# A change to a kernel

A Trainium2 kernel in Tile. Each change is traced through the code before it is run; then its result is given, and at the end why.

## The inputs

From the reference program:

~~~python
D_MODEL = 1024
BATCH = 1
SEQ = 512
DEPTH = 2
N_EVEN = (DEPTH + 1) // 2
N_ODD = DEPTH // 2
EPS = 1e-6
GLA_HEADS = 4
GLA_DK = 64
GLA_DV = 128
GLA_RANK = 16
GLA_TAU = 16.0
GLA_CHUNK = 64
GLA_QK = GLA_HEADS * GLA_DK
GLA_V = GLA_HEADS * GLA_DV
SWA_HEADS = 8
SWA_KV_HEADS = 2
SWA_HEAD_DIM = 64
SWA_GROUP = SWA_HEADS // SWA_KV_HEADS
WINDOW = 128
SWA_BLOCK = 128
SWA_Q = SWA_HEADS * SWA_HEAD_DIM
SWA_KV = SWA_KV_HEADS * SWA_HEAD_DIM
N_BUCKETS = 32
MAX_DISTANCE = 128
IN_SPLITS = (GLA_QK, GLA_QK, GLA_V, GLA_V, GLA_RANK, SWA_Q, SWA_KV, SWA_KV)
IN_COLS = GLA_QK + GLA_QK + GLA_V + GLA_V + GLA_RANK + SWA_Q + SWA_KV + SWA_KV
MIX_OUT = GLA_V + SWA_Q
POOL_WINDOWS = (2, 4, 8, 16)
POOL_GROUP = D_MODEL // 4
D_FF = 4 * D_MODEL
kernel_name = "hybrid_gla_swa_pool_adaln"
_drawn_inputs = setup_inputs
def setup_inputs(seed: int = 0) -> dict:
    key = jax.random.key(seed)
    ks = jax.random.split(key, 17)
    f32 = jnp.float32
    nrm = lambda k, s: jax.random.normal(k, s, f32)
    return {
        "x": nrm(ks[0], (BATCH, SEQ, D_MODEL)),
        "c": nrm(ks[1], (BATCH, D_MODEL)),
        "norm_w": 1.0 + 0.05 * nrm(ks[2], (DEPTH, 2, D_MODEL)),
        "ada_w": nrm(ks[3], (DEPTH, 2, D_MODEL, 3 * D_MODEL)) * (0.5 * D_MODEL ** -0.5),
        "ada_b": 0.01 * nrm(ks[4], (DEPTH, 2, 3 * D_MODEL)),
        "attn_w_in": nrm(ks[5], (N_EVEN, D_MODEL, IN_COLS)) * D_MODEL ** -0.5,
        "gla_w_gate": nrm(ks[6], (N_EVEN, GLA_RANK, GLA_QK)) * GLA_RANK ** -0.5,
        "gla_b_gate": 0.1 * nrm(ks[7], (N_EVEN, GLA_QK)),
        "gla_norm_w": 1.0 + 0.05 * nrm(ks[8], (N_EVEN, GLA_DV)),
        "attn_sinks": 0.5 * nrm(ks[9], (N_EVEN, SWA_HEADS)),
        "attn_w_out": nrm(ks[10], (N_EVEN, MIX_OUT, D_MODEL)) * MIX_OUT ** -0.5,
        "rel_bias": 0.5 * nrm(ks[11], (N_BUCKETS, SWA_HEADS)),
        "pool_w": nrm(ks[12], (N_ODD, 4, POOL_GROUP, POOL_GROUP)) * POOL_GROUP ** -0.5,
        "pool_scale": 1.0 + 0.1 * nrm(ks[13], (N_ODD, D_MODEL)),
        "mlp_w1": nrm(ks[14], (DEPTH, D_MODEL, D_FF)) * D_MODEL ** -0.5,
        "mlp_w2": nrm(ks[15], (DEPTH, D_FF, D_MODEL)) * D_FF ** -0.5,
        "final_norm_w": 1.0 + 0.05 * nrm(ks[16], (D_MODEL,)),
    }
def setup_inputs(seed=0):
    import zlib
    import numpy as np
    out = dict(_drawn_inputs(seed))
    spreads = {}
    factors = {'gla_b_gate': 7.136,
     'gla_norm_w': 7.063,
     'attn_sinks': 8.0,
     'rel_bias': 2.931,
     'pool_scale': 3.237}
    for name, (base, spread) in spreads.items():
        noise = np.random.default_rng([zlib.crc32(name.encode()), seed]).standard_normal(out[name].shape)
        drawn = base * np.exp(spread * noise) if base else spread * noise
        out[name] = __import__('jax').numpy.asarray(drawn.astype(out[name].dtype))
    for name, factor in factors.items():
        out[name] = (out[name] * factor).astype(out[name].dtype)
    return out
~~~

## The kernel

This version passes the check below. Parts that the changes do not touch are left out, as marked.

~~~python
import math
from contextlib import ExitStack
import numpy as np
import concourse.bass as bass
import concourse.tile as tile
from concourse import mybir
from concourse.masks import make_identity
from concourse._compat import with_exitstack
F32 = mybir.dt.float32
F32R = mybir.dt.float32r
I32 = mybir.dt.int32
AF = mybir.ActivationFunctionType
ALU = mybir.AluOpType
AX = mybir.AxisListType
P = 128
T = 512
D = 1024
ND = D // P
NT = T // P
FF = 4096
FC = 512
NFC = FF // FC
EPS = 1e-6
LR = 384
RAW = 1024
HALF = T // 2
PAD = 16
# ... lines 28 to 43 left out
def _bands():
    bands = np.zeros((P, 4, HALF), np.float32)
    starts = np.zeros((P, 4, PAD), np.float32)
    for g in range(4):
        w = 2 << g
        for s in range(P):
            bands[s, g, s : s + w] = 1.0 / w
            bands[s, g, s] -= 1.0
            for t in range(s, w - 1):
                starts[s, g, t] = 1.0 / (t + 1) - 1.0 / w
    return bands, starts
class _InOrder:
    def __init__(self, tc, engine):
        self.tc, self.engine = tc, engine
    def __getattr__(self, name):
        f = getattr(self.engine, name)
        return lambda *args, **kw: self.tc.keep_in_program_order(f(*args, **kw))
@with_exitstack
def trunk(ctx: ExitStack, tc: tile.TileContext, ins, out):
    nc = tc.nc
    V, S, G, TE = nc.vector, nc.scalar, nc.gpsimd, nc.tensor
    PSUM = bass.MemoryType.PSUM
    const = ctx.enter_context(tc.tile_pool(name="const", bufs=1))
    xpool = ctx.enter_context(tc.tile_pool(name="xpool", bufs=1))
    h_a = ctx.enter_context(tc.tile_pool(name="h_a", bufs=1))
    wraw = ctx.enter_context(tc.tile_pool(name="wraw", bufs=4))
    wsplit = ctx.enter_context(tc.tile_pool(name="wsplit", bufs=4))
    work = ctx.enter_context(tc.tile_pool(name="work", bufs=2))
    ps_mm = ctx.enter_context(tc.tile_pool(name="ps_mm", bufs=3, space=PSUM))
    ps_sc = ctx.enter_context(tc.tile_pool(name="ps_sc", bufs=2, space=PSUM))
    ps_tp = ctx.enter_context(tc.tile_pool(name="ps_tp", bufs=1, space=PSUM))
    ps_po = ctx.enter_context(tc.tile_pool(name="ps_po", bufs=1, space=PSUM))
    ps_ad = ctx.enter_context(tc.tile_pool(name="ps_ad", bufs=1, space=PSUM))
    uid = [0]
    def nm(s):
        uid[0] += 1
        return f"{s}_{uid[0]}"
    def mm_ps():
        return ps_mm.tile([P, 512], F32, tag="mm", name=nm("mm"))
    def sc_ps():
        return ps_sc.tile([P, 512], F32, tag="sc", name=nm("sc"))
    def tp_ps():
        return ps_tp.tile([P, 512], F32, tag="tp", name=nm("tp"))
    def po_ps():
        return ps_po.tile([P, 512], F32, tag="po", name=nm("po"))
    def ad_ps():
        return ps_ad.tile([P, 512], F32, tag="ad", name=nm("ad"))
    def wk(tag, shape, dt=F32, bufs=None):
        kw = {} if bufs is None else {"bufs": bufs}
        return work.tile(list(shape), dt, tag=tag, name=nm(tag), **kw)
    HALVES = (slice(0, HALF), slice(HALF, T))
    Q = _InOrder(tc, nc.sync)
    c_sb = const.tile([P, ND], F32, name="c_sb")
    Q.dma_start(c_sb, ins["c"][0].rearrange("(p k) -> p k", p=P))
    first = ExitStack()
    fpool = first.enter_context(tc.tile_pool(name="first", bufs=1))
    big = lambda name: fpool.tile([P, D], F32, tag="big", name=nm(name), bufs=14)
    wv00 = ins["ada_w"][0, 0].rearrange("(p k) n -> p k n", p=P)
    def ada_loads(j0, nj):
        w = nj * P
        kt_ = 1024 // (2 * w)
        tiles = []
        for k0 in range(0, ND, kt_):
            rv = big("adaw").rearrange("p (s k n) -> p s k n", s=2, k=kt_)
            for s in range(2):
                c0 = 1024 * s + j0 * P
                Q.dma_start(rv[:, s], wv00[:, k0 : k0 + kt_, c0 : c0 + w])
            tiles.append(rv)
        return tiles
# ... lines 113 to 116 left out
    ident = const.tile([P, P], F32, name="ident")
# ... lines 118 to 125 left out
    inv_d = const.tile([P, P], F32, name="inv_d")
    G.memset(inv_d, 1.0 / D)
    inv_v = const.tile([P, P], F32, name="inv_v")
    G.memset(inv_v, 1.0 / P)
    one_col = const.tile([P, 63], F32, name="one_col")
    G.memset(one_col, 0.0)
    G.memset(one_col[:, 31:32], 1.0)
    eps = const.tile([P, 1], F32, name="eps")
    G.memset(eps, EPS)
    S.preload_act_table_set("natural_log_exp_and_others")
    sc = const.tile([P, ND], F32, name="sc")
    ec = const.tile([P, ND], F32, name="ec")
    S.activation(ec, c_sb, AF.Exp, scale=-1.0)
    V.tensor_scalar(ec, ec, 1.0, None, op0=ALU.add)
    V.reciprocal(ec, ec)
    V.tensor_tensor(sc, c_sb, ec, op=ALU.mult)
    cols_b = const.tile([P, 96], F32, name="cols_b")
    cols_n = const.tile([P, 32], F32, name="cols_n")
    tp = tp_ps()[:, 0:P]
    TE.transpose(tp, rows_b, ident)
    S.copy(cols_b, tp[:, 0:96])
    V.tensor_scalar(cols_n, tp[:, 96:P], -0.5, None, op0=ALU.mult)
    cols_v = const.tile([P, 11], F32, name="cols_v")
    tp = po_ps()
    TE.transpose(tp[:, 0:11], rows_v, ident[0:11, 0:11])
    S.copy(cols_v, tp[:, 0:11])
    V.tensor_scalar(cols_v[:, 8:9], cols_v[:, 8:9], -0.5, None, op0=ALU.mult)
    gnw = cols_v[:, 8:9]
    bgate = lambda j: cols_v[:, 9 + j : 10 + j]
    x = [xpool.tile([P, T], F32, name=f"x{j}") for j in range(ND)]
    sqsum = {}
    def add_square(j, hf, n_, fast=False):
        new, xj = (lambda: wk("acc", (P, T))[:, 0:HALF]) if fast else (lambda: wk("sq", (P, HALF))), x[j][:, HALVES[hf]]
        if n_ == 0:
            sqsum[hf] = [wk("sqsum", (P, HALF))]
        elif n_ == 1 and fast:
            sqsum[hf].append(pp.tile([P, HALF], F32, tag="sqsum2", name=nm("sqsum2")))
        i = n_ % len(sqsum[hf])
        if n_ < len(sqsum[hf]) and (n_ == 0 or fast):
            S.activation(sqsum[hf][i], xj, AF.Square)
        else:
            sq = new()
            S.activation(sq, xj, AF.Square)
            e = V if i == 1 or n_ == ND - 1 else G
            e.tensor_tensor(sqsum[hf][i], sqsum[hf][i], sq, op=ALU.add)
        if n_ == ND - 1 and fast:
            V.tensor_tensor(sqsum[hf][0], sqsum[hf][0], sqsum[hf][1], op=ALU.add)
    def rsqrt2(ms, y0, u):
        S.activation(y0, ms, AF.Ln, bias=eps)
        S.activation(y0, y0, AF.Exp, scale=-0.5)
        S.activation(u, y0, AF.Square)
        V.scalar_tensor_tensor(u, ms, EPS, u, op0=ALU.add, op1=ALU.mult)
        V.scalar_tensor_tensor(u, u, 3.0, y0, op0=ALU.subtract, op1=ALU.mult)
        return u
    def rstd(hf, cols=HALF):
        ps = ad_ps()[:, 0:cols]
        if cols == HALF:
            TE.matmul(ps, inv_d, sqsum[hf][0], start=True, stop=True)
        else:
            for b in range(cols):
                TE.matmul(ps[:, b : b + 1], sqsum[hf][0][:, b * P : (b + 1) * P], inv_d[:, 0:1], start=True, stop=True)
        return rsqrt2(ps, wk("rs_y", (P, HALF))[:, 0:cols], wk("rs_u", (P, HALF))[:, 0:cols])
    mods = {}
    for l in range(2):
        for s in range(2):
            mods[l, s] = (const.tile([P, 24], F32, name=f"mod{l}{s}"), const.tile([P, ND], F32, name=f"amul{l}{s}"))
    ada_rows = const.tile([P, P], F32, name="ada_rows")
    G.memset(ada_rows, 0.0)
    def ada_sum(accs, m_view, b_view, n):
        ada_bias(ada_cross(accs, n), m_view, b_view)
    def ada_bias(ps, m_view, b_view):
        if len(m_view.shape) == 3:
            ps = ps.rearrange("p (s j) -> p s j", s=2)
        V.tensor_tensor(m_view, ps, b_view, op=ALU.add)
    def ada_cross(accs, n):
        ps = ad_ps()[:, 0:n]
        for j in range(n):
            for i, acc in enumerate(accs):
                TE.matmul(ps[:, j : j + 1], acc(j), one_col[:, 31:32], start=i == 0, stop=i == len(accs) - 1)
        return ps
    def ada_acc(acc, rv, sk, first):
        if first:
            V.tensor_scalar(acc, rv, sk, None, op0=ALU.mult)
        else:
            V.scalar_tensor_tensor(acc, rv, sk, acc, op0=ALU.mult, op1=ALU.add)
    def ada_cols(l, s, c0, share=1):
        mod, am = mods[l, s]
        acc = wk("acc", (P, T))
        wv = ins["ada_w"][l, s].rearrange("(p k) n -> p k n", p=P)
        for k0 in range(0, ND, 2):
            rt = wraw.tile([P, RAW], F32, tag="raw", name=nm("adaw"))
            rv = rt.rearrange("p (k n) -> p k n", k=2)
            nc.sync.dma_start(rv, wv[:, k0 : k0 + 2, c0 : c0 + 512])
            if k0 < ND - 2 * share:
                for k in range(2):
                    ada_acc(acc, rv[:, k], sc[:, k0 + k : k0 + k + 1], k0 + k == 0)
            else:
                for k in range(2):
                    S.mul(rv[:, k], rv[:, k], sc[:, k0 + k : k0 + k + 1])
                G.tensor_tensor(rv[:, 0], rv[:, 0], rv[:, 1], op=ALU.add)
                G.tensor_tensor(acc, acc, rv[:, 0], op=ALU.add)
        n_, o = c0 // 512, 8 * (2 * l + s)
        r = o + n_
        ps = ad_ps()[:, 0:P]
        for j in range(4):
            TE.matmul(ps[32 * j : 32 * j + 32], one_col[:, 31 - r : 63 - r], acc[:, j * P : (j + 1) * P],
                      start=True, stop=True)
        V.tensor_tensor(ada_rows, ada_rows, ps, op=ALU.add)
        if n_ == 5 or n_ == 3 and l == 0:
            n0 = 4 if l == 0 and n_ == 5 else 0
            ps = ad_ps()[:, 0 : 4 * (n_ + 1 - n0)]
            TE.matmul(ps, ada_rows, ident.rearrange("p (j c) -> p c j", c=32)[:, o + n0 : r + 1], start=True, stop=True)
            b0 = (l * 2 + s) * 24
            V.tensor_tensor(mod[:, 4 * n0 : 4 * n_ + 4], ps, cols_b[:, b0 + 4 * n0 : b0 + 4 * n_ + 4], op=ALU.add)
            if n0 == 0:
                b0 = (l * 2 + s) * 8
                V.scalar_tensor_tensor(am, mod[:, 8:16], 1.0, cols_n[:, b0 : b0 + 8], op0=ALU.add, op1=ALU.mult)
    def new_h(pool):
        return ([pool.tile([P, T], F32R, tag=f"hh{j}", name=nm("hh")) for j in range(ND)],
                [pool.tile([P, T], F32R, tag=f"hl{j}", name=nm("hl")) for j in range(ND)])
    def make_h(l, s, h, j, ts, rs, mix=False):
        mod, am = mods[l, s]
        t = wk("ht", (P, HALF))
        hj, lj, shift, scale = h[0][j][:, ts], h[1][j][:, ts], mod[:, j : j + 1], am[:, j : j + 1]
        if mix and j % 2:
            V.tensor_tensor(t, x[j][:, ts], rs, op=ALU.mult)
            S.activation(hj, t, AF.Identity, bias=shift, scale=scale)
            S.activation(t, t, AF.Identity, bias=shift, scale=scale)
            G.tensor_tensor(lj, t, hj.bitcast(F32), op=ALU.subtract)
        else:
            V.scalar_tensor_tensor(t, x[j][:, ts], scale, rs, op0=ALU.mult, op1=ALU.mult)
            S.activation(hj, t, AF.Identity, bias=shift)
            V.scalar_tensor_tensor(lj, t, shift, hj.bitcast(F32), op0=ALU.add, op1=ALU.subtract)
    spare = []
    turn = [0]
    def load_w(src, a, b, parts=1, lo=V):
        n = a * b
        rt = wraw.tile([P, RAW], F32, tag="raw", name=nm("w"))
        if parts == 1:
            nc.sync.dma_start(rt[:, :n].rearrange("p (a b) -> p a b", a=a), src)
        else:
            dst = rt[:, :n].rearrange("p (a c b) -> p a c b", a=a, c=parts)
            for i in range(parts):
                nc.sync.dma_start(dst[:, :, i], src[:, :, i])
        pool = wsplit
        if spare:
            turn[0] += 1
            if turn[0] % 6 >= 4:
                pool = spare[0]
        th = pool.tile([P, RAW], F32R, tag="wh", name=nm("wh"))
        tl = pool.tile([P, RAW], F32R, tag="wl", name=nm("wl"))
        S.copy(th[:, :n], rt[:, :n])
        lo.tensor_tensor(tl[:, :n], rt[:, :n], th[:, :n].bitcast(F32), op=ALU.subtract)
        return (
            th[:, :n].rearrange("p (a b) -> p a b", a=a),
            tl[:, :n].rearrange("p (a b) -> p a b", a=a),
        )
    def mm3(ps, wh, wl, ah, al, start, stop):
        TE.matmul(ps, wh, ah, start=start, stop=False)
        TE.matmul(ps, wh, al, start=False, stop=False)
        TE.matmul(ps, wl, ah, start=False, stop=stop)
    def x_update(j, ps, g, ts=slice(0, T)):
        V.scalar_tensor_tensor(x[j][:, ts], ps, g, x[j][:, ts], op0=ALU.mult, op1=ALU.add)
    def down_halves(tiles, ah, al, g, ks, between, squares=True):
        for hf, ts in enumerate(HALVES):
            for j in range(ND):
# ... lines 292 to 307 left out
    V, S, G, TE = [_InOrder(tc, e) for e in (V, S, G, TE)]
    def w_loads(j0, nj):
        tiles = []
        for j in range(j0, j0 + nj):
            rt = big("w")
            Q.dma_start(rt[:, 0:768], w_in[:, j, 1552:2320])
            tiles.append(rt)
        return tiles
    def w_hi(raws):
        his = []
        for rt in raws:
            th = wsplit.tile([P, RAW], F32R, tag="wh", name=nm("wh"))
            S.copy(th[:, 0:768], rt[:, 0:768])
            his.append(th)
        return his
    def w_lo(raws, his):
        los = []
        for rt, th in zip(raws, his):
            tl = wsplit.tile([P, RAW], F32R, tag="wl", name=nm("wl"))
            G.tensor_tensor(tl[:, 0:768], rt[:, 0:768], th[:, 0:768].bitcast(F32), op=ALU.subtract)
            los.append(tl)
        return los
    def ada_on_dve(rvs, ks, acc, first):
        kt_ = ND // len(rvs)
        for k in ks:
            ada_acc(acc, rvs[k // kt_][:, :, k % kt_], sc[:, k : k + 1], first and k == ks[0])
    def ada_on_act(rvs, acc):
        for k in range(2):
            S.mul(rvs[0][:, :, k], rvs[0][:, :, k], sc[:, k : k + 1])
        G.tensor_tensor(acc, rvs[0][:, :, 0], rvs[0][:, :, 1], op=ALU.add)
    def ada_psum(nj, acc):
        return ada_cross([lambda j: acc[:, j // nj, j % nj * P : (j % nj + 1) * P]], 2 * nj)
    def ada_mod(j0, nj, ps):
        some = lambda t: t.rearrange("p (s j) -> p s j", s=2)[:, :, j0 : j0 + nj]
        ada_bias(ps, some(mod00[:, 0:16]), some(cols_b[:, 0:16]))
        js = slice(j0, j0 + nj)
        V.scalar_tensor_tensor(am00[:, js], mod00[:, 8 + j0 : 8 + j0 + nj], 1.0, cols_n[:, js],
                               op0=ALU.add, op1=ALU.mult)
    new_acc = lambda nj: wk("acc", (P, T))[:, : 2 * nj * P].rearrange("p (s n) -> p s n", s=2)
    acc = new_acc(1)
    ada_on_dve(ada_first, range(ND), acc, True)
    ss = fpool.tile([P, NT], F32, name="ss")
    sy = fpool.tile([P, NT], F32, name="sy")
# ... lines 351 to 353 left out
    def x_in(tb, js):
        for j in js:
            TE.transpose(tps[j][:, tb * P : (tb + 1) * P], xin[tb][:, j * P : (j + 1) * P], ident)
    def rs_bcast(tb):
        TE.matmul(rs00[:, tb * P : (tb + 1) * P], ss[:, tb : tb + 1].broadcast_to([P, P]), ident, start=True, stop=True)
    def x_copy(j, e):
        e(x[j], tps[j])
    def rms_of(t0, t1, between=None):
        s_, y_ = ss[:, t0:t1], sy[:, t0:t1]
        V.tensor_scalar(s_, s_, 1.0 / D, EPS, op0=ALU.mult, op1=ALU.add)
        S.activation(y_, s_, AF.Ln)
        S.activation(y_, y_, AF.Exp, scale=-0.5)
        if between:
            between()
        V.tensor_tensor(s_, s_, y_, op=ALU.mult)
        V.tensor_tensor(s_, s_, y_, op=ALU.mult)
        V.scalar_tensor_tensor(s_, s_, 3.0, y_, op0=ALU.subtract, op1=ALU.mult)
# ... lines 371 to 374 left out
        S.activation(sqx, xin[tb], AF.Square, accum_out=ss[:, tb : tb + 1])
# ... lines 376 to 384 left out
    def x_scaled(j):
        xr[j] = fpool.tile([P, T], F32, tag="xr", name=nm("xr"), bufs=4)
        V.tensor_tensor(xr[j], x[j], rs00, op=ALU.mult)
    def h_parts(j):
        S.activation(hh[j], xr[j], AF.Identity, bias=mod00[:, j : j + 1], scale=am00[:, j : j + 1])
        S.activation(xr[j], xr[j], AF.Identity, bias=mod00[:, j : j + 1], scale=am00[:, j : j + 1])
    def h_lo(j):
        G.tensor_tensor(hl[j], xr[j], hh[j].bitcast(F32), op=ALU.subtract)
# ... lines 393 to 395 left out
    def load_stage(i):
        if 0 < i < n:
            loads[i] = ada_loads(*stages[i])
        if i < n:
            raws[i] = w_loads(*stages[i])
    def qkv(i, k_):
        j0, nj = stages[i]
        his, los = parts[i]
        for j in range(j0, j0 + nj):
            w, a = ((his, hh), (los, hh), (his, hl))[k_]
            for c in range(6):
                TE.matmul(qkv_ps[c], w[j - j0][:, c * P : (c + 1) * P], a[j], start=j == 0 and k_ == 0,
                          stop=j == ND - 1 and k_ == 2)
# ... lines 409 to 413 left out
    def split_w(i):
        his = w_hi(raws[i])
        parts[i] = (his, w_lo(raws[i], his))
    def x_late(j):
        tps.append(ad_ps())
        for tb in range(NT):
            x_in(tb, (j,))
        x_copy(j, V.tensor_copy)
    split_w(0)
    x_copy(2, S.copy)
    for i, (j0, nj) in enumerate(stages):
# ... lines 425 to 427 left out
        if more:
            n0, nn = stages[i + 1]
            rvs = loads[i + 1]
            acc, acc2 = new_acc(nn), fpool.tile([P, T], F32, tag="acc2", name=nm("acc2"), bufs=2)
# ... lines 432 to 461 left out
    V, S, G, TE = nc.vector, nc.scalar, nc.gpsimd, nc.tensor
    first.close()
    with ExitStack() as st:
        gp_ = st.enter_context(tc.tile_pool(name="gla", bufs=1))
        gw = st.enter_context(tc.tile_pool(name="gla_w", bufs=2))
        swa_stack = ExitStack()
        sp = swa_stack.enter_context(tc.tile_pool(name="swa", bufs=1, side="right"))
        sw = swa_stack.enter_context(tc.tile_pool(name="swa_w", bufs=2, side="right"))
        relb = sp.tile([33, 8], F32, name="relb")
        V.memset(relb, -1e30)
        G.dma_start(relb[0:32], ins["rel_bias"])
        buck = sw.tile([P, T], F32, tag="pT", name="buck")[0:33, 0:LR]
        G.dma_start(buck, ins["bucket_rows"])
        sink_in = sp.tile([P, 8], F32, name="sink_in")
        G.dma_start(sink_in, ins["attn_sinks"][0].partition_broadcast(P))
        sink = sp.tile([P, 8], F32, name="sink")
# ... lines 478 to 480 left out
        wgate = gp_.tile([16, 256], F32, name="wgate")
        G.dma_start(wgate, ins["gla_w_gate"][0])
        caus = gp_.tile([P, 2, P], F32, name="caus")
        G.memset(caus, 1.0)
        G.affine_select(out=caus, in_=caus, compare_op=ALU.is_ge, fill=0.0, base=0,
                        pattern=[[0, 2], [1, P]], channel_multiplier=-1)
# ... lines 487 to 489 left out
        rb = sw.tile([P, T], F32, tag="pT", name="rb")[0:8, 0:LR]
# ... lines 491 to 493 left out
        bias = [sp.tile([P, 4, 256], F32, name=f"bias{i}") for i in range(2)]
# ... lines 495 to 499 left out
        q2 = [sp.tile([P, T], F32R, name=f"q2_{i}") for i in range(8)]
        kh = [sp.tile([P, T], F32R, name=f"kh{i}") for i in range(2)]
        kl = [sp.tile([P, T], F32R, name=f"kl{i}") for i in range(2)]
# ... lines 503 to 516 left out
        vT = sw.tile([P, T], F32, tag="pT", name="vT")
# ... lines 518 to 521 left out
        sv = sp.tile([P, NT, P], F32, name="sv")
        V.tensor_copy(sv.rearrange("p a b -> p (a b)"), tp)
        osw = [gp_.tile([P, T], F32, name=f"osw{i}") for i in range(4)]
        def swa(n, kv):
# ... lines 526 to 529 left out
            s_sb = sw.tile([P, 4, 256], F32, tag="s", name=nm("s"))
# ... lines 531 to 538 left out
            m = sw.tile([P, 4], F32, tag="m", name=nm("m"))
            V.tensor_reduce(m, s_sb[:, :, lo:], axis=AX.X, op=ALU.max)
            V.tensor_tensor(m, m, sink[:, hs], op=ALU.max)
            es = sw.tile([P, 4], F32, tag="es", name=nm("es"))
            V.tensor_tensor(es, sink[:, hs], m, op=ALU.subtract)
            V.tensor_scalar(m, m, -1.0, None, op0=ALU.mult)
            den = sw.tile([P, 4], F32, tag="den", name=nm("den"))
# ... lines 546 to 555 left out
            for kb in kbs:
# ... lines 557 to 559 left out
                pT = sw.tile([P, T], F32, tag="pT", name=nm("pT"))
# ... lines 561 to 566 left out
        def proj(tiles, c0, m=P):
            ps = mm_ps()
            for k in range(ND):
                wh, wl, kk = tiles[k]
                mm3(ps[0:m], wh[:, kk, c0 : c0 + m], wl[:, kk, c0 : c0 + m], hh[k], hl[k], k == 0, k == ND - 1)
            return ps
        def load_cols(c0, n, per):
            by = []
            for k0 in range(0, ND, per):
                wh, wl = load_w(w_in[:, k0 : k0 + per, c0 : c0 + n], per, n, lo=G)
                by += [(wh, wl, i) for i in range(per)]
            return by
        def load_w_pair(i):
            by = []
            for k0 in (0, 4):
                src = w_in[:, k0 : k0 + 4, 0:512].rearrange("p k (b n) -> p k b n", b=2)
                wh, wl = load_w(src[:, :, :, i * P : (i + 1) * P], 4, 256, 2, lo=G)
                by += [(wh, wl, ii) for ii in range(4)]
            return by
        b_ = [gp_.tile([P, T], F32, name=f"b{i}") for i in range(2)]
        qt = [gp_.tile([P, T], F32, name=f"gq{i}") for i in range(2)]
        kt = [gp_.tile([P, T], F32, name=f"gk{i}") for i in range(2)]
        dec = [gp_.tile([P, 8], F32, name=f"dec{i}") for i in range(2)]
        kn = gp_.tile([P, NT, 256], F32, name="kn")
        gv = [gp_.tile([P, T], F32, name=f"gv{i}") for i in range(NT)]
        wt = {}
        def gates():
            t = load_cols(1536, 16, 8)
            glr = gw.tile([P, T], F32, tag="gm", name="glr")[0:16]
            S.copy(glr, proj(t, 0, 16)[0:16])
            wt["qk", 0] = load_w_pair(0)
            for i in range(2):
                ps = mm_ps()
                TE.matmul(ps, wgate[:, i * P : (i + 1) * P], glr, start=True, stop=True)
                e = gw.tile([P, T], F32, tag="ga", name=nm("ga"))
                S.activation(e, ps, AF.Abs, bias=bgate(i))
                mn = gw.tile([P, T], F32, tag="gm", name=nm("gm"))
# ... lines 604 to 610 left out
        def q_block(i):
            e = gw.tile([P, T], F32, tag="ga", name=nm("ge"))
            S.activation(e, b_[i], AF.Exp, scale=1.0 / 16)
            V.scalar_tensor_tensor(qt[i], proj(wt["qk", i], 0), 0.125, e, op0=ALU.mult, op1=ALU.mult)
            bl = b_[i].rearrange("p (n c) -> p n c", c=64)[:, :, 63:64]
            S.activation(dec[i], bl.rearrange("p n c -> p (n c)"), AF.Exp, scale=1.0 / 16)
        def k_block(i):
            e = gw.tile([P, T], F32, tag="gm", name=nm("ge"))
            S.activation(e, b_[i], AF.Exp, scale=-1.0 / 16)
            V.tensor_tensor(kt[i], proj(wt["qk", i], P), e, op=ALU.mult)
            if i == 0:
                wt["qk", 1] = load_w_pair(1)
        def k_end(i):
            e = gw.tile([P, T], F32, tag="ga", name=nm("ke"))
            V.tensor_tensor(e.rearrange("p (n c) -> p n c", c=64), kt[i].rearrange("p (n c) -> p n c", c=64),
                            dec[i].unsqueeze(2).broadcast_to([P, 8, 64]), op=ALU.mult)
            tp = mm_ps()
            for tb in range(NT):
                TE.transpose(tp[:, tb * P : (tb + 1) * P], e[:, tb * P : (tb + 1) * P], ident)
            S.copy(kn[:, :, i * P : (i + 1) * P], tp.rearrange("p (a b) -> p a b", a=NT))
# ... lines 631 to 668 left out
        h_b = ctx.enter_context(tc.tile_pool(name="h_b", bufs=1, side="right"))
        lp = late.enter_context(tc.tile_pool(name="late", bufs=1, side="right"))
        lw = late.enter_context(tc.tile_pool(name="late_w", bufs=2, side="right"))
        gg = lp.tile([P, 4, T], F32, name="gg")
        def gg_block(i):
            if i == 0:
                wt["g", 1] = load_cols(1280, 256, 4)
            S.activation(gg[:, i % 2 * 2 + i // 2], proj(wt["g", i // 2], i % 2 * P), AF.Silu)
        oh, ol = new_h(h_a)
        carry = [None]
        def gla_intra(tb):
            ts_ = slice(tb * P, (tb + 1) * P)
            aT = lw.tile([P, 4, P], F32, tag="aT", name=nm("aT"))
            G.memset(aT, 0.0)
            for o in range(2):
                ps = sc_ps().rearrange("p (h i) -> p h i", h=4)
                for i in range(2):
                    TE.matmul(ps[:, i], kt[i][rows2[o], ts_], qt[i][rows2[o], ts_], start=True, stop=True)
                V.copy_predicated(aT[:, 2 * o : 2 * o + 2], caus.bitcast(I32), ps[:, 0:2])
            return aT
        def gla_state(tb):
            state = carry[0]
            states = [state]
            for cc in range(2):
# ... lines 693 to 701 left out
                new = gw.tile([P, 256], F32, tag="state", name=nm("state"), bufs=4)
# ... lines 703 to 713 left out
        def gla_out(tb, aT, inter):
            ts_ = slice(tb * P, (tb + 1) * P)
            on = lw.tile([P, T], F32, tag="on", name=nm("on"))
            sq = gw.tile([P, T], F32, tag="ga", name=nm("osq"))
# ... lines 718 to 733 left out
            rs = rsqrt2(pm, gw.tile([P, T], F32, tag="gm", name=nm("gy")), gw.tile([P, T], F32, tag="ga", name=nm("gu")))
# ... lines 735 to 743 left out
        def swa_out(jp):
            wh, wl = load_w(w_out[:, 4:8, jp * 256 : jp * 256 + 256], 4, 256, lo=G)
            for j in (2 * jp, 2 * jp + 1):
                ps = mm_ps()
                cs = slice(j % 2 * P, (j % 2 + 1) * P)
                for i in range(4):
                    mm3(ps, wh[:, i, cs], wl[:, i, cs], oh[4 + i], ol[4 + i], i == 0, i == 3)
                x_update(j, ps, mod00[:, 16 + j : 17 + j])
# ... lines 752 to 768 left out
        def h_half(hf):
            rs = rstd(hf)
            for j in range(ND):
                make_h(0, 1, h, j, HALVES[hf], rs)
        down_halves(tiles, lambda i: oh[i], lambda i: ol[i], mod00[:, 16:24], 4, h_half)
        late.close()
    gp = ctx.enter_context(tc.tile_pool(name="mlp", bufs=2))
    spare.append(ctx.enter_context(tc.tile_pool(name="wsplit2", bufs=2)))
    class Mlp:
        def __init__(self, l, h):
            self.h, self.gate = h, mods[l, 1][0][:, 16:24]
            self.w1 = ins["mlp_w1"][l].rearrange("(k p) f -> p k f", p=P)
            self.w2 = ins["mlp_w2"][l].rearrange("(f p) d -> p f d", p=P)
        def new_g(self):
            return (gp.tile([P, 4, T], F32R, tag="gh", name=nm("gh")), gp.tile([P, 4, T], F32R, tag="gl", name=nm("gl")))
        def act(self, g, f, ts, ps):
            gh, gl = g
            r = gp.tile([P, T], F32, tag="r", name=nm("r"))[:, 0 : ts.stop - ts.start]
            S.activation(r, ps, AF.Relu)
            S.activation(gh[:, f, ts], r, AF.Square)
            V.tensor_tensor(r, r, r, op=ALU.mult)
            V.tensor_tensor(gl[:, f, ts], r, gh[:, f, ts].bitcast(F32), op=ALU.subtract)
        def load_first(self, lo):
            self.gs = [self.new_g(), self.new_g()]
            self.first = {(fp, k0): load_w(self.w1[:, k0 : k0 + 4, 256 * fp : 256 * fp + 256], 4, 256, lo=lo)
                          for fp in range(3) for k0 in (0, 4)}
        def up_part(self, ps, f, k, ts):
            (hh, hl), (wh, wl) = self.h, self.first[f // 2, k // 4 * 4]
            cs = slice(f % 2 * P, (f % 2 + 1) * P)
            mm3(ps, wh[:, k % 4, cs], wl[:, k % 4, cs], hh[k][:, ts], hl[k][:, ts], k == 0, k == ND - 1)
        def up_half(self, hf, wide, banks):
            ts = HALVES[hf]
            for fs in [range(wide)] + [[f] for f in range(wide, 6)]:
                pss = [banks()[:, 0:HALF] for f in fs]
                for k in range(ND):
                    for ps, f in zip(pss, fs):
                        self.up_part(ps, f, k, ts)
                for ps, f in zip(pss, fs):
                    self.act(self.gs[f // 4], f % 4, ts, ps)
        def up(self, c, g=None):
            hh, hl = self.h
            f0 = 2 if g else 0
            g = g or self.new_g()
            for f in range(f0, 4):
                if f % 2 == 0:
# ... lines 814 to 825 left out
        def down(self, c, g):
            gh, gl = g
            for j in range(ND):
                if j % 2 == 0:
                    wh, wl = load_w(self.w2[:, 4 * c : 4 * c + 4, j * P : j * P + 256], 4, 256)
                ps = mm_ps()
                cs = slice(j % 2 * P, (j % 2 + 1) * P)
                for f in range(4):
                    mm3(ps, wh[:, f, cs], wl[:, f, cs], gh[:, f], gl[:, f], f == 0, f == 3)
                x_update(j, ps, self.gate[:, j : j + 1])
        def middle(self, last, filler):
            gs = self.gs
            for c in range(1, NFC):
                g = self.up(c, gs[1] if c == 1 else None)
                if c > 1:
                    gs.append(g)
                if c - 1 < last:
                    self.down(c - 1, gs[c - 1])
                filler(c)
    def filler0(c):
        if c == 7:
            pool_load()
        if c <= 6:
            ada_cols(1, 0, 512 * (c - 1))
            ada_cols(1, 1, 512 * (c - 1))
    pool_stack = ExitStack()
    pp = pool_stack.enter_context(tc.tile_pool(name="poolm", bufs=1))
    gs = const.tile([P, ND], F32, name="gs")
    mod10, am10 = mods[1, 0]
    band_h = pp.tile([P, 4, HALF], F32R, name="band_h")
    first_h = pp.tile([P, 4, PAD], F32R, name="first_h")
    first_l = pp.tile([P, 4, PAD], F32R, name="first_l")
    shift_w = pp.tile([P, 4, 256], F32, name="shift_w")
    shift_h = pp.tile([P, ND], F32R, name="shift_h")
    shift_l = pp.tile([P, ND], F32R, name="shift_l")
    pw_h, pw_l, u_h, u_l, u_parts, u_ps = {}, {}, {}, {}, {}, {}
    four = [0]
    def bank4():
        four[0] += 1
        return (sc_ps, sc_ps, tp_ps, po_ps)[(four[0] - 1) % 4]()
    def h_tile(i, hi, name):
        return h_a.tile([P, T], F32R, tag=f"{'hh' if hi else 'hl'}{i}", name=nm(name))
    def pool_load():
        rt = wraw.tile([P, RAW], F32, tag="raw", name=nm("band"))
# ... lines 870 to 872 left out
        rt = wraw.tile([P, RAW], F32, tag="raw", name=nm("band"))
# ... lines 874 to 876 left out
        V.tensor_tensor(first_l, rv, first_h.bitcast(F32), op=ALU.subtract)
# ... lines 878 to 881 left out
        for g in range(4):
            if g % 2 == 0:
                rt = wraw.tile([P, RAW], F32, tag="raw", name=nm("pw"))
# ... lines 885 to 898 left out
    part = lambda lo, j: h1[lo][j][:, HALVES[1]]
    def pool_a(hf, j):
        V.scalar_tensor_tensor(part(1, j), x[j][:, HALVES[hf]], am10[:, j : j + 1], part(0, j).bitcast(F32),
                               op0=ALU.mult, op1=ALU.subtract)
    def pool_in(hf, g):
        ps = u_ps[hf, g] = bank4()
        for b in range(2):
            tb, o = slice(b * P, (b + 1) * P), ps[:, 256 * b : 256 * b + 256]
            for j in (2 * g, 2 * g + 1):
                a_h, a_l = part(0, j)[:, tb], part(1, j)[:, tb]
                TE.matmul(o, a_h, pw_h[j], start=j % 2 == 0, stop=False)
                TE.matmul(o, a_h, pw_l[j], start=False, stop=False)
                TE.matmul(o, a_l, pw_h[j], start=False, stop=j % 2 == 1)
    def pool_scale_u(hf, g):
        ps, rs = u_ps[hf, g], rs_u[hf]
        th, tl = h_tile(4 * hf + g, True, "uh"), h_tile(4 * hf + g, False, "ul")
        for b in range(2):
            o = ps[:, 256 * b : 256 * b + 256]
            V.scalar_tensor_tensor(o, o, rs[:, b : b + 1], shift_w[:, g], op0=ALU.mult, op1=ALU.add)
            u_h[2 * hf + b, g], u_l[2 * hf + b, g] = [t_[:, 256 * b : 256 * b + 256] for t_ in (th, tl)]
        S.copy(th, ps)
        u_parts[hf, g] = th, tl
    def pool_lo_u(hf, g):
        th, tl = u_parts[hf, g]
        V.tensor_tensor(tl, u_ps[hf, g], th.bitcast(F32), op=ALU.subtract)
    def pool_out(hf, n):
        g, b0 = n // 2, 2 * hf
        cs = slice(n % 2 * P, (n % 2 + 1) * P)
        ps = out_ps[hf, n] = bank4()[:, 0:HALF]
        mms = []
        for u in (u_h, u_l):
            mms.append((ps, u[b0, g][:, cs], band_h[:, g]))
        if hf:
            for u in (u_h, u_l):
                mms.append((ps[:, 0:PAD], u[b0 - 1, g][:, cs], band_h[:, g, P : P + PAD]))
        else:
            for u, r in ((u_h, first_h), (u_h, first_l), (u_l, first_h)):
                mms.append((ps[:, 0:PAD], u[0, g][:, cs], r[:, g]))
        for u in (u_h, u_l):
            mms.append((ps[:, P:HALF], u[b0 + 1, g][:, cs], band_h[:, g, 0:P]))
        for i, (o, lhs, rhs) in enumerate(mms):
            TE.matmul(o, lhs, rhs, start=i == 0, stop=i == len(mms) - 1)
    mlp0 = Mlp(0, h)
    mlp0.load_first(V)
    alternate = [0]
    def tp_po():
        alternate[0] += 1
        return (po_ps, tp_ps)[alternate[0] % 2]()
    for hf in range(2):
        mlp0.up_half(hf, 2, tp_po)
    mlp0.middle(6, filler0)
    h1 = new_h(h_b)
    mlp1 = Mlp(1, h1)
    out_ps, rs_u, rs_h, down_ps, up_ps, counts = {}, {}, {}, {}, {}, {}
    turn[0] = -1
    tiles, again = [[load_w(mlp0.w2[:, 24:32, j * P : (j + 1) * P], 8, P, lo=G) for j in js] for js in (range(ND), range(2))]
    mlp1.load_first(G)
    def nth(*key):
        counts[key] = counts.get(key, -1) + 1
        return counts[key]
    def s_down(hf, j, part):
        ts, (wh, wl) = HALVES[hf], (again if hf and j < 2 else tiles)[j]
        if part != "b":
            down_ps[hf, j] = mm_ps()[:, 0:HALF]
        for f in {"": range(8), "a": range(4), "b": range(4, 8)}[part]:
            gh, gl = mlp0.gs[6 + f // 4]
            mm3(down_ps[hf, j], wh[:, f], wl[:, f], gh[:, f % 4, ts], gl[:, f % 4, ts], f == 0, f == 7)
    def s_x(hf, j, _):
        x_update(j, down_ps[hf, j], mlp0.gate[:, j : j + 1], HALVES[hf])
        add_square(j, hf, nth("x", hf))
        S.mul(part(0, j), x[j][:, HALVES[hf]], am10[:, j : j + 1])
    def s_y(hf, n, _):
        x_update(n, out_ps[hf, n], gs[:, n : n + 1], HALVES[hf])
        add_square(n, hf, nth("y", hf), True)
    def s_r(hf, *_):
        rs_u[hf] = rstd(hf, 2)
    def s_R(hf, *_):
        rs_h[hf] = rstd(hf)
    def s_f(hf, f, part):
        if part != "b":
            up_ps[hf, f] = mm_ps()[:, 0:HALF]
        for k in {"": range(8), "a": range(4), "b": range(4, 8)}[part]:
            mlp1.up_part(up_ps[hf, f], f, k, HALVES[hf])
    steps = {
        "d": s_down, "x": s_x, "y": s_y, "r": s_r, "R": s_R, "f": s_f,
        "a": lambda hf, j, _: pool_a(hf, j),
        "u": lambda hf, g, _: pool_in(hf, g),
        "s": lambda hf, g, _: pool_scale_u(hf, g),
        "t": lambda hf, g, _: pool_lo_u(hf, g),
        "b": lambda hf, n, _: pool_out(hf, n),
        "h": lambda hf, j, _: make_h(1, 1, h1, j, HALVES[hf], rs_h[hf], True),
        "g": lambda hf, f, _: mlp1.act(mlp1.gs[f // 4], f % 4, HALVES[hf], up_ps[hf, f]),
    }
    E = mybir.EngineType
    with tc.manual_schedule(engines={E.PE, E.DVE, E.Activation}):
        for step in ("dA0 xA0 aA0 dA1 xA1 aA1 dA2 xA2 aA2 uA0 dA3 xA3 aA3 dA4 xA4 aA4 uA1 dA5 xA5 aA5 dA6 xA6 aA6 uA2 "
            "dA7 xA7 aA7 dB2 rA uA3 "
            "sA0 sA1 tA0 dB3 xB2 sA2 tA1 bA0 sA3 tA2 yA0 aB2 dB4a tA3 "
            "bA2 bA1 xB3 yA2 yA1 dB4b aB3 bA4 bA3 yA4 yA3 dB5a xB4 bA6 bA5 yA6 yA5 aB4 dB5b bA7 yA7 uB1 "
            "xB5 dB6 RA aB5 dB7 xB6 aB6 hA0 hA1 hA2 uB2 dB0 xB7 aB7 hA3 hA4 hA5 uB3 dB1 xB0 aB0 hA6 hA7 "
            "xB1 aB1 fA0 rB uB0 fA1 gA0 "
            "sB1 sB2 tB1 bB2 sB3 tB2 yB2 fA2a gA1 "
            "bB4 sB0 tB3 yB4 bB3 yB3 fA2b tB0 bB6 bB5 yB6 yB5 fA3a gA2 bB0 bB7 yB0 yB7 fA3b bB1 yB1 "
            "fA4 gA3 RB fA5 gA4 hB0 hB1 hB2 hB3 gA5 hB4 hB5 hB6 hB7 "
        ).split():
            steps[step[0]]("AB".index(step[1]), int(step[2:3] or 0), step[3:])
    pool_stack.close()
    mlp1.up_half(1, 3, mm_ps)
    fp = ctx.enter_context(tc.tile_pool(name="fin", bufs=2))
    fwb = fp.tile([P, D], F32, name="fwb", bufs=1)
    nc.sync.dma_start(fwb, ins["final_norm_w"].partition_broadcast(P))
    ss = fp.tile([P, 24], F32, name="ss", bufs=1)
    outs = {}
    def finish(hf, j):
        for tb in (2 * hf, 2 * hf + 1):
            if j % 4 == 0:
                outs[tb, j // 4] = sc_ps() if j < 4 else (tp_ps if tb % 2 else po_ps)()
            TE.transpose(outs[tb, j // 4][:, j % 4 * P : (j % 4 + 1) * P], x[j][:, tb * P : (tb + 1) * P], ident)
            if j in (3, 6, 7):
                c, c0, c1 = {3: (0, 0, 512), 6: (1, 0, 384), 7: (2, 384, 512)}[j]
                S.activation(wk("acc", (P, T))[:, c0:c1], outs[tb, j // 4][:, c0:c1], AF.Square,
                             accum_out=ss[:, 4 * tb + c : 4 * tb + c + 1])
            if j == ND - 1:
                r, y = ss[:, 16 + tb : 17 + tb], ss[:, 20 + tb : 21 + tb]
                V.reduce_sum(r, ss[:, 4 * tb : 4 * tb + 3], axis=AX.X)
                V.tensor_scalar(r, r, 1.0 / D, EPS, op0=ALU.mult, op1=ALU.add)
                S.activation(y, r, AF.Ln)
                S.activation(y, y, AF.Exp, scale=-0.5)
                V.scalar_tensor_tensor(r, r, y, y, op0=ALU.mult, op1=ALU.mult)
                V.tensor_scalar(r, r, -0.5, 1.5, op0=ALU.mult, op1=ALU.add)
                V.tensor_tensor(r, r, y, op=ALU.mult)
                o = wraw.tile([P, RAW], F32, tag="raw", name=nm("o"))
# ... lines 1031 to 1036 left out
    gh, gl = mlp1.gs[7]
    down_halves(tiles, lambda i: gh[:, i], lambda i: gl[:, i], mlp1.gate, 4, finish, False)
_INS = ["x", "c", "norm_w", "ada_w", "ada_b", "attn_w_in", "gla_w_gate", "gla_b_gate", "gla_norm_w",
        "attn_sinks", "attn_w_out", "rel_bias", "pool_w", "pool_scale", "mlp_w1", "mlp_w2", "final_norm_w"]
def kernel(**inputs):
# ... lines 1042 to 1048 left out
    for name, a in given.items():
        arrays[f"in_{name}"] = a
        aps[name] = nc.dram_tensor(f"in_{name}", a.shape, mybir.dt.from_np(a.dtype), kind="ExternalInput").ap()
    out = nc.dram_tensor("out_0", (1, T, D), F32, kind="ExternalOutput").ap()
# ... lines 1053 to 1057 left out
~~~

## The check

Each version is built for the chip and then run in the instruction-level simulator with its race detector on. The run must end, and the outputs must be finite and agree with the reference within bounds. A version can fail by a data race, a semaphore race, a deadlock, NaN or inf, wrong values, a read of memory that it has not written, or a refusal by the build. The simulator fills memory that was never written with NaN and refuses most reads of bytes that still belong to an earlier tile. Tile gives a tile its slot at its first write; tiles of one tag take their slots in the order in which the code first writes them, while other ready work may be reordered; a deadlock over slots is found when the kernel is built.

## Change 1, to the kernel above

~~~diff
--- before.py
+++ after.py
@@ -154,22 +154,26 @@
     bgate = lambda j: cols_v[:, 9 + j : 10 + j]
     x = [xpool.tile([P, T], F32, name=f"x{j}") for j in range(ND)]
     sqsum = {}
-    def add_square(j, hf, n_, fast=False):
-        new, xj = (lambda: wk("acc", (P, T))[:, 0:HALF]) if fast else (lambda: wk("sq", (P, HALF))), x[j][:, HALVES[hf]]
+    def add_square(j, hf, n_):
+        square(j, hf, n_)()
+    def square(j, hf, n_, fast=False):
+        xj, sums = x[j][:, HALVES[hf]], sqsum.get(hf)
         if n_ == 0:
-            sqsum[hf] = [wk("sqsum", (P, HALF))]
+            sums = sqsum[hf] = [wk("sqsum", (P, HALF))]
         elif n_ == 1 and fast:
-            sqsum[hf].append(pp.tile([P, HALF], F32, tag="sqsum2", name=nm("sqsum2")))
-        i = n_ % len(sqsum[hf])
-        if n_ < len(sqsum[hf]) and (n_ == 0 or fast):
-            S.activation(sqsum[hf][i], xj, AF.Square)
-        else:
-            sq = new()
-            S.activation(sq, xj, AF.Square)
+            sums.append(pp.tile([P, HALF], F32, tag="sqsum2", name=nm("sqsum2")))
+        i = n_ % len(sums)
+        if n_ == 0 or n_ == 1 and fast:
+            S.activation(sums[i], xj, AF.Square)
+            return lambda: None
+        sq = wk("acc", (P, T))[:, 0:HALF] if fast else wk("sq", (P, HALF))
+        S.activation(sq, xj, AF.Square)
+        def add():
             e = V if i == 1 or n_ == ND - 1 else G
-            e.tensor_tensor(sqsum[hf][i], sqsum[hf][i], sq, op=ALU.add)
-        if n_ == ND - 1 and fast:
-            V.tensor_tensor(sqsum[hf][0], sqsum[hf][0], sqsum[hf][1], op=ALU.add)
+            e.tensor_tensor(sums[i], sums[i], sq, op=ALU.add)
+            if n_ == ND - 1 and fast:
+                V.tensor_tensor(sums[0], sums[0], sums[1], op=ALU.add)
+        return add
     def rsqrt2(ms, y0, u):
         S.activation(y0, ms, AF.Ln, bias=eps)
         S.activation(y0, y0, AF.Exp, scale=-0.5)
@@ -244,18 +248,19 @@
         return ([pool.tile([P, T], F32R, tag=f"hh{j}", name=nm("hh")) for j in range(ND)],
                 [pool.tile([P, T], F32R, tag=f"hl{j}", name=nm("hl")) for j in range(ND)])
     def make_h(l, s, h, j, ts, rs, mix=False):
+        split_h(l, s, h, j, ts, rs, mix)()
+    def split_h(l, s, h, j, ts, rs, mix):
         mod, am = mods[l, s]
         t = wk("ht", (P, HALF))
         hj, lj, shift, scale = h[0][j][:, ts], h[1][j][:, ts], mod[:, j : j + 1], am[:, j : j + 1]
-        if mix and j % 2:
+        if mix:
             V.tensor_tensor(t, x[j][:, ts], rs, op=ALU.mult)
             S.activation(hj, t, AF.Identity, bias=shift, scale=scale)
             S.activation(t, t, AF.Identity, bias=shift, scale=scale)
-            G.tensor_tensor(lj, t, hj.bitcast(F32), op=ALU.subtract)
-        else:
-            V.scalar_tensor_tensor(t, x[j][:, ts], scale, rs, op0=ALU.mult, op1=ALU.mult)
-            S.activation(hj, t, AF.Identity, bias=shift)
-            V.scalar_tensor_tensor(lj, t, shift, hj.bitcast(F32), op0=ALU.add, op1=ALU.subtract)
+            return lambda: G.tensor_tensor(lj, t, hj.bitcast(F32), op=ALU.subtract)
+        V.scalar_tensor_tensor(t, x[j][:, ts], scale, rs, op0=ALU.mult, op1=ALU.mult)
+        S.activation(hj, t, AF.Identity, bias=shift)
+        return lambda: V.scalar_tensor_tensor(lj, t, shift, hj.bitcast(F32), op0=ALU.add, op1=ALU.subtract)
     spare = []
     turn = [0]
     def load_w(src, a, b, parts=1, lo=V):
@@ -782,12 +787,16 @@
         def new_g(self):
             return (gp.tile([P, 4, T], F32R, tag="gh", name=nm("gh")), gp.tile([P, 4, T], F32R, tag="gl", name=nm("gl")))
         def act(self, g, f, ts, ps):
+            self.act_parts(g, f, ts, ps)()
+        def act_parts(self, g, f, ts, ps):
             gh, gl = g
             r = gp.tile([P, T], F32, tag="r", name=nm("r"))[:, 0 : ts.stop - ts.start]
             S.activation(r, ps, AF.Relu)
             S.activation(gh[:, f, ts], r, AF.Square)
-            V.tensor_tensor(r, r, r, op=ALU.mult)
-            V.tensor_tensor(gl[:, f, ts], r, gh[:, f, ts].bitcast(F32), op=ALU.subtract)
+            def lo():
+                V.tensor_tensor(r, r, r, op=ALU.mult)
+                V.tensor_tensor(gl[:, f, ts], r, gh[:, f, ts].bitcast(F32), op=ALU.subtract)
+            return lo
         def load_first(self, lo):
             self.gs = [self.new_g(), self.new_g()]
             self.first = {(fp, k0): load_w(self.w1[:, k0 : k0 + 4, 256 * fp : 256 * fp + 256], 4, 256, lo=lo)
@@ -949,57 +958,65 @@
     mlp0.middle(6, filler0)
     h1 = new_h(h_b)
     mlp1 = Mlp(1, h1)
-    out_ps, rs_u, rs_h, down_ps, up_ps, counts = {}, {}, {}, {}, {}, {}
+    out_ps, rs_u, rs_h, down_ps, up_ps, counts, adds, h_los, g_los = [{} for i in range(9)]
     turn[0] = -1
     tiles, again = [[load_w(mlp0.w2[:, 24:32, j * P : (j + 1) * P], 8, P, lo=G) for j in js] for js in (range(ND), range(2))]
     mlp1.load_first(G)
+    PIECES = {"": range(8), "a": range(4), "b": range(4, 8), "c": range(6), "d": range(6, 8)}
     def nth(*key):
         counts[key] = counts.get(key, -1) + 1
         return counts[key]
     def s_down(hf, j, part):
         ts, (wh, wl) = HALVES[hf], (again if hf and j < 2 else tiles)[j]
-        if part != "b":
+        if part in ("", "a", "c"):
             down_ps[hf, j] = mm_ps()[:, 0:HALF]
-        for f in {"": range(8), "a": range(4), "b": range(4, 8)}[part]:
+        for f in PIECES[part]:
             gh, gl = mlp0.gs[6 + f // 4]
             mm3(down_ps[hf, j], wh[:, f], wl[:, f], gh[:, f % 4, ts], gl[:, f % 4, ts], f == 0, f == 7)
     def s_x(hf, j, _):
         x_update(j, down_ps[hf, j], mlp0.gate[:, j : j + 1], HALVES[hf])
-        add_square(j, hf, nth("x", hf))
+    def s_X(hf, j, _):
+        adds[hf, j] = square(j, hf, nth("x", hf))
         S.mul(part(0, j), x[j][:, HALVES[hf]], am10[:, j : j + 1])
     def s_y(hf, n, _):
         x_update(n, out_ps[hf, n], gs[:, n : n + 1], HALVES[hf])
-        add_square(n, hf, nth("y", hf), True)
+        adds[hf, n] = square(n, hf, nth("y", hf), True)
     def s_r(hf, *_):
         rs_u[hf] = rstd(hf, 2)
     def s_R(hf, *_):
         rs_h[hf] = rstd(hf)
     def s_f(hf, f, part):
-        if part != "b":
+        if part in ("", "a", "c"):
             up_ps[hf, f] = mm_ps()[:, 0:HALF]
-        for k in {"": range(8), "a": range(4), "b": range(4, 8)}[part]:
+        for k in PIECES[part]:
             mlp1.up_part(up_ps[hf, f], f, k, HALVES[hf])
+    def s_h(hf, j, _):
+        h_los[hf, j] = split_h(1, 1, h1, j, HALVES[hf], rs_h[hf], False)
+    def s_g(hf, f, _):
+        g_los[hf, f] = mlp1.act_parts(mlp1.gs[f // 4], f % 4, HALVES[hf], up_ps[hf, f])
     steps = {
-        "d": s_down, "x": s_x, "y": s_y, "r": s_r, "R": s_R, "f": s_f,
+        "d": s_down, "x": s_x, "X": s_X, "y": s_y, "r": s_r, "R": s_R, "f": s_f,
         "a": lambda hf, j, _: pool_a(hf, j),
         "u": lambda hf, g, _: pool_in(hf, g),
         "s": lambda hf, g, _: pool_scale_u(hf, g),
         "t": lambda hf, g, _: pool_lo_u(hf, g),
         "b": lambda hf, n, _: pool_out(hf, n),
-        "h": lambda hf, j, _: make_h(1, 1, h1, j, HALVES[hf], rs_h[hf], True),
-        "g": lambda hf, f, _: mlp1.act(mlp1.gs[f // 4], f % 4, HALVES[hf], up_ps[hf, f]),
+        "q": lambda hf, j, _: adds[hf, j](),
+        "h": s_h,
+        "l": lambda hf, j, _: h_los[hf, j](),
+        "g": s_g,
+        "e": lambda hf, f, _: g_los[hf, f](),
     }
     E = mybir.EngineType
     with tc.manual_schedule(engines={E.PE, E.DVE, E.Activation}):
-        for step in ("dA0 xA0 aA0 dA1 xA1 aA1 dA2 xA2 aA2 uA0 dA3 xA3 aA3 dA4 xA4 aA4 uA1 dA5 xA5 aA5 dA6 xA6 aA6 uA2 "
-            "dA7 xA7 aA7 dB2 rA uA3 "
-            "sA0 sA1 tA0 dB3 xB2 sA2 tA1 bA0 sA3 tA2 yA0 aB2 dB4a tA3 "
-            "bA2 bA1 xB3 yA2 yA1 dB4b aB3 bA4 bA3 yA4 yA3 dB5a xB4 bA6 bA5 yA6 yA5 aB4 dB5b bA7 yA7 uB1 "
-            "xB5 dB6 RA aB5 dB7 xB6 aB6 hA0 hA1 hA2 uB2 dB0 xB7 aB7 hA3 hA4 hA5 uB3 dB1 xB0 aB0 hA6 hA7 "
-            "xB1 aB1 fA0 rB uB0 fA1 gA0 "
-            "sB1 sB2 tB1 bB2 sB3 tB2 yB2 fA2a gA1 "
-            "bB4 sB0 tB3 yB4 bB3 yB3 fA2b tB0 bB6 bB5 yB6 yB5 fA3a gA2 bB0 bB7 yB0 yB7 fA3b bB1 yB1 "
-            "fA4 gA3 RB fA5 gA4 hB0 hB1 hB2 hB3 gA5 hB4 hB5 hB6 hB7 "
+        for step in ("dA0 xA0 XA0 qA0 aA0 dA1 xA1 XA1 qA1 aA1 dA2 xA2 XA2 qA2 aA2 uA0 dA3 xA3 XA3 qA3 aA3 dA4 xA4 XA4 qA4 aA4 uA1 "
+            "dA5 xA5 XA5 qA5 aA5 dA6 xA6 XA6 qA6 aA6 uA2 dA7 xA7 XA7 qA7 aA7 dB2c rA dB2d xB2 uA3 "
+            "sA0 sA1 tA0 XB2 sA2 tA1 dB3 bA0 dB4a sA3 yA0 tA2 tA3 bA2 bA1 xB3 XB3 aB2 yA2 yA1 qB3 aB3 dB4b "
+            "bA4 yA4 bA3 yA3 qA1 qA4 dB5a xB4 XB4 bA6 yA6 qA3 aB4 qB4 bA5 yA5 qA6 dB5b qA5 xB5 XB5 bA7 yA7 uB1 aB5 qB5 qA7 "
+            "dB6a RA dB6b hA0 xB6 XB6 hA1 lA0 aB6 qB6 hA2 lA1 dB7 uB2 hA3 lA2 xB7 XB7 hA4 lA3 aB7 qB7 hA5 lA4 dB0 uB3 "
+            "hA6 lA5 xB0 XB0 hA7 lA6 aB0 qB0 lA7 dB1 xB1 XB1 qB1 aB1 "
+            "fA0c rB fA0d uB0 gA0 fA1 sB1 sB2 tB1 sB3 tB2 sB0 bB2 yB2 tB3 bB4 yB4 tB0 fA2a gA1 bB3 yB3 bB6 yB6 qB3 qB6 eA0 fA2b "
+            "bB5 yB5 bB0 yB0 qB5 qB0 eA1 fA3a bB7 yB7 bB1 yB1 qB7 qB1 fA3b gA2 fA4a RB fA4b eA2 gA3 eA3 fA5 hB0 hB1 lB0 hB2 lB1 hB3 lB2 gA4 hB4 lB3 hB5 lB4 eA4 hB6 lB5 gA5 hB7 lB6 eA5 lB7 "
         ).split():
             steps[step[0]]("AB".index(step[1]), int(step[2:3] or 0), step[3:])
     pool_stack.close()
~~~

### Trace

1. The diff, in order.
- `square` returns a closure that adds `sq` into `sums`; `add_square` calls it at once. Tags `sq` and `acc` (2 slots each), `sqsum` (2), `sqsum2` (1).
- `split_h` returns the closure that writes the low part `lj`; tag `ht` (2 slots).
- `act_parts` returns the two Vector operations; tag `r` (2 slots).
- Nine dictionaries, and `PIECES` with new cuts "c" = 0..5 and "d" = 6..7.
- `s_x` loses its square and `S.mul` to the new step `X`; `q`, `l`, `e` run the deferred closures; `h` uses `mix=False`.
- A new step string orders PE, DVE and Activation. Pool is not in that `engines` set.

2. Names and parsing. Nine targets receive `{} for i in range(9)`, so the unpacking fits. "dB2c" gives half 1, index 2, part "c"; `down_ps` is created for "", "a" and "c". c+d covers f = 0..7, with start at f == 0 and stop at f == 7. "rA" gives index 0 through `or 0`. "fA0c"/"fA0d" go the same way in `s_f`. Each "a" has a later "b" and each "c" a later "d".

3. Are all deferred closures run, and is the key `(hf, j)` overwritten early? X and y share `adds`.
- A, X steps: each qAj follows its XAj directly, before any yA.
- B, X order is 2,3,4,5,6,7,0,1. XB2 is n=0 and returns a no-op, so a missing qB2 loses nothing. qB3, qB4, qB5, qB6, qB7, qB0 and qB1 all appear before yB2.
- A, y order is 0,2,1,4,3,6,5,7; n ≥ 2 are 1,4,3,6,5,7, and the string has qA1 qA4 qA3 qA6 qA5 qA7.
- B, y order is 2,4,3,6,5,0,7,1; n ≥ 2 are 3,6,5,0,7,1, with qB3 qB6 qB5 qB0 qB7 qB1.
The lists match; no sum loses a term.

4. Do the sums close before they are read? qA7 is n=7: it adds into `sums[1]`, then `sums[0] += sums[1]`. qA5 (n=6, into `sums[0]` on G) is traced earlier, so the dependency is seen. RA follows qA7, RB follows qB1, rA follows qA7 of the X round, rB follows qB1 of the X round. The closure holds its own `sums`, so replacement of `sqsum[hf]` at yA0 cannot redirect it.
`sqsum` slots: XA0 first, XB2 second, yA0 third (needs the first, last read by rA, earlier), yB2 fourth (yA0's, last read by RA, and XB2's, last read by rB, are both free earlier). `sqsum2`: yA2 until qA7, then yB4. All close.

5. `acc` with two slots is the tight one. yA1 takes tile 1, yA4 tile 2, yA3 tile 3, while "yA3 qA1 qA4" puts tile 1's reader after tile 3's first write in the text. Does Activation wait on something that waits on Activation? Tile 1's add is n=2, i = 0, so `e` is G. Pool is outside the fixed order, and this add needs only yA0's sum and yA1's square, both earlier on Activation. It can be placed while yA3's square waits, and then the slot is free. No edge runs from yA3 back to that add.
Continuing: yA6 (tile 4) needs tile 2, read by qA4 on V. V's order has qA4 before yA6's update, and it needs only yA4's square. yA5 (tile 5) needs tile 3: qA3 precedes. yA7 (tile 6) needs tile 4: qA6 precedes.
B: yB3 and yB6, then qB3 qB6; yB5 and yB0, then qB5 qB0; yB7 and yB1, then qB7 qB1. Each pair is emptied before the next. Had tile 1's add been on V it would sit behind yA3's `x_update`, but that reads PSUM and not tile 3, so even there no cycle appears.

6. `sq`: each B tile is added (qB3, qB4, ...) before the next X. Never two pending.

7. `ht`: hA0 tile 1, hA1 tile 2, lA0 frees 1, hA2 tile 3, lA1 frees 2, and so on to hA7 lA6 ... lA7. With `mix=False` t's first write and last read are both on V, so V's own order has lA0 before hA2. lA0 needs S's `hj` for j=0, which needs only t. B: hB0 hB1 lB0 hB2 lB1 ... hB7 lB6 eA5 lB7. All sixteen l steps exist, and lA7 precedes fA0c, the first reader of the A half.

8. `r`: gA0, gA1, eA0, eA1, gA2, eA2, gA3, eA3, gA4, eA4, gA5, eA5. gA2 needs eA0, gA3 needs eA1, gA4 needs eA2, gA5 needs eA3; each is earlier. In `lo`, r is squared in place after S read it for `gh`, as traced. `gh`/`gl` tiles of `mlp1.gs[0]` need those of `mlp0.gs[6]`, last read by dB1, before gA0.

9. PSUM. `mm` (3 slots): dB5a needs dB2's, freed by xB2; fA3a needs fA0's, freed by gA0; fA4a needs fA1's, gA1; fA5 needs fA2's, gA2. Each freeing step comes earlier.
`bank4` sequence: uA0 uA1 uA2 uA3 | bA0 bA2 bA1 bA4 | bA3 bA6 bA5 bA7 | uB1 uB2 uB3 uB0 | bB2 bB4 bB3 bB6 | bB5 bB0 bB7 bB1, as sc, sc, tp, po. bA0 needs tA0, bA2 needs tA1, bA1 needs tA2, bA4 needs tA3: "tA2 tA3 bA2 bA1" satisfies them. bB2 needs tB1, bB4 tB2, bB3 tB3, bB6 tB0: "bB2 yB2 tB3 bB4 yB4 tB0 ... bB3 yB3 bB6" satisfies them. The later rows need the y of the row before, present each time.
Does rA between dB2c and dB2d break an accumulation group? The Trainium skill's PSUM page says a first matmul clears the bits of its own 2 KiB bank on the quadrants written; rA writes the `ad` bank, dB2 an `mm` bank. The same holds for RA inside dB6 and RB inside fA4.

10. Pool operands. `part(0, j)` is written by XB j: XB2 comes after uA1, XB4 and XB5 after uA2, XB6 after uA3, XB0 and XB1 after uA0. aB2 follows XB2, and uB1 follows aB2 and aB3; uB2 follows aB5, uB3 follows aB7, uB0 follows aB1. bA0 reads low tiles from tA0, bA4 from tA2, bA6 from tA3; bB4 from tB2, bB0 from tB0. hB overwrites HALVES[1] only after every uB. x is read by XB and aB before yB changes it.

11. Weights. `turn` gives tiles 4, 5 and loads 10, 11 to the spare pool; dB order 2,3,4,5,6,7,0,1 is unchanged, so `again` and `mlp1.first` receive slots in the old sequence. fA0 uses loads 10 and 11, freed after dB4 and dB5.

12. Operand legality. In `split_h`'s second branch V reads x, rs and t in SBUF and writes F32R SBUF, as the layer-0 call does. No new PSUM operand is added. `down_halves` and `finish` are partly left out; the printed signatures of `add_square(j, hf, n_)` and `make_h` still accept three and seven arguments.

13. Weighing: no lost add, no read before its writer and no slot cycle was found. The riskiest access is yA3's square taking `acc` tile 3 ahead of qA1 in the text; `e = V if i == 1 or n_ == ND - 1 else G` puts that add on unfixed Pool and closes it. The forecast is a pass, with the residual risk a slot deadlock at build.

Verdict before the run: it passes the check (chance of passing: 88 in 100).

### Result

The version passed the check.

## Why change 1 passed

A near version read memory that it had not written, or went out of bounds:

~~~text
RuntimeError: Attempt to read data for psum tensor mm_970_5738 (id: 261) accessed memory that's potentially conflicting with
  - mm_961_5634 (line 82, id: 256)
~~~

From that version to this one:

~~~diff
--- before.py
+++ after.py
@@ -969,5 +969,5 @@
     def s_down(hf, j, part):
         ts, (wh, wl) = HALVES[hf], (again if hf and j < 2 else tiles)[j]
-        if part != "b":
+        if part in ("", "a", "c"):
             down_ps[hf, j] = mm_ps()[:, 0:HALF]
         for f in PIECES[part]:
@@ -987,5 +987,5 @@
         rs_h[hf] = rstd(hf)
     def s_f(hf, f, part):
-        if part != "b":
+        if part in ("", "a", "c"):
             up_ps[hf, f] = mm_ps()[:, 0:HALF]
         for k in PIECES[part]:
~~~

The new order cuts half-B's tile 2 into "dB2c rA dB2d", and likewise dB6, fA0 and others. It holds because `s_down` takes a bank only under `if part in ("", "a", "c"):`, so "d" goes on in the bank that "c" opened: f = 0..5 then f = 6, 7, start at f == 0, stop at f == 7, one accumulation group of 24 matmuls.

The near version kept `if part != "b":`. There "d" took a second `mm_ps()`, and `down_ps[1, 2]` came to name it. Its first matmul has f = 6, so start is false and it accumulates.

The names fit step by step. If dA6's bank is mm_961, then sq is 962, uA2's bank 963, dA7's 964, sq 965, dB2c's 966, rA's `ad`, `rs_y` and `rs_u` 967 to 969, and dB2d's 970. With three `mm` slots, 970 follows 961 in one slot. The message names that pair; the reader is likely the accumulating matmul.

The rule that an accumulating matmul adds to what the bank holds where the `has_written` bit is set is the Trainium skill's (PSUM); the refusal of an earlier tile's bytes is the check's. Without that refusal, `x_update` would read a bank without the f = 0..5 terms (not run).

`s_f` has the same guard for fA0c and fA0d; its old form was not reached in that run.

On a chip. No chip run of this version is shown, and a pass in the simulator leaves that open.

The trace in hindsight. The forecast was right. Step 2 decided it: "`down_ps` is created for "", "a" and "c"", with start at f == 0 and stop at f == 7; it applies the same to `s_f`. That is the line the near version lacked. Step 9 adds that rA, placed inside the open group, writes the `ad` bank.

The last step ranks the `acc` slot at yA3 as the riskiest; the near run failed at the piece guard instead, and no run shown tests that slot by itself. Step 5 took it that unfixed Pool work (qA1) may be placed ahead of yA3's square; the result settles that no deadlock arose at build. `finish` and `down_halves` stayed partly unseen, as step 12 says.

To carry over. When an accumulation is cut into newly named pieces, check for each piece name whether it takes a new PSUM tile, and that only the piece holding the start matmul does.
